# A change to a kernel

A Trainium2 kernel in Tile. Each change is traced through the code before it is run; then its result is given, and at the end why.

## The inputs

From the reference program:

~~~python
D_MODEL = 2048
BATCH = 1
SEQ = 256
DEPTH = 1
DEC_BATCH = 1
DEC_SEQ = 64
PAST_LEN = 128
CHUNK = 64
Q_BLOCK = 128
EPS = 1e-6
NEG = -1e30
N_BRANCH = 4
BRANCH_W = D_MODEL // 4
HEAD_D = 64
H_A = BRANCH_W // HEAD_D
H_B = BRANCH_W // HEAD_D
N_PREV_CHUNKS = 8
B_REACH = N_PREV_CHUNKS * CHUNK
REL_CLIP = 256
H_C = BRANCH_W // (2 * HEAD_D)
T5_BUCKETS = 32
T5_MAX_DIST = 512
H_D = BRANCH_W // HEAD_D
MLA_NOPE = 64
MLA_ROPE = 32
MLA_V = 64
Q_LORA = 3 * D_MODEL // 16
KV_LORA = D_MODEL // 16
ROPE_THETA = 10000.0
MLA_SCALE = (MLA_NOPE + MLA_ROPE) ** -0.5
IN_WIDTHS = (3 * BRANCH_W, 3 * BRANCH_W, 3 * BRANCH_W, Q_LORA + KV_LORA + MLA_ROPE,
             N_BRANCH * BRANCH_W, N_BRANCH * D_MODEL)
D_IN = sum(IN_WIDTHS)
SPLIT_POINTS = tuple(int(c) for c in np.cumsum(IN_WIDTHS)[:-1])
kernel_name = 'hybrid_streaming_encoder_step'
_first_inputs = setup_inputs
_narrow_inputs = setup_inputs
~~~

The reference program's inputs, by name, type and shape:

~~~text
x_prompt: float32 [1, 256, 2048]
x_sample: float32 [1, 64, 2048]
cache_sb_k: float32 [1, 1, 128, 8, 64]
cache_sb_v: float32 [1, 1, 128, 8, 64]
cache_band_k: float32 [1, 1, 128, 8, 64]
cache_band_v: float32 [1, 1, 128, 8, 64]
cache_diff_k: float32 [1, 1, 128, 4, 2, 64]
cache_diff_v: float32 [1, 1, 128, 4, 128]
cache_mla_ckv: float32 [1, 1, 128, 128]
cache_mla_krope: float32 [1, 1, 128, 32]
norm_pre: float32 [1, 2048]
norm_post: float32 [1, 2048]
w_in: float32 [1, 2048, 15392]
band_bias: float32 [1, 513, 8]
t5_table: float32 [32, 4]
diff_lambda: float32 [1, 4, 64]
diff_subln: float32 [1, 128]
mla_q_norm: float32 [1, 384]
mla_w_q_up: float32 [1, 384, 768]
mla_kv_norm: float32 [1, 128]
mla_w_kv_up: float32 [1, 128, 1024]
w_branch: float32 [1, 4, 512, 2048]
w_out: float32 [1, 2048, 2048]
~~~

## The kernel

This version passes the check below. Parts that the changes do not touch are left out, as marked.

~~~python
import math
from contextlib import ExitStack
import numpy as np
import concourse.bass as bass
import concourse.tile as tile
from concourse import mybir
from concourse._compat import with_exitstack
F32 = mybir.dt.float32
F32R = mybir.dt.float32r
AF = mybir.ActivationFunctionType
OP = mybir.AluOpType
AX = mybir.AxisListType
D = 2048
KC = D // 128
SP = 256
SS = 64
T = SP + SS
PAST = 128
EPS = 1e-6
NEG = -1e30
DIN = 15392
# ... lines 22 to 35 stand in the diff
    ce[:, C_MD:C_MD + 128] = i[:, None] < i[None, :]
    m = (i[:64, None] < i[None, :64]).astype(np.float32)
    ce[:64, C_MS:C_MS + 64] = m
    ce[:64, C_MS + 64:C_MS + 128] = m
    inv = np.float32(10000.0) ** (-np.arange(0, 32, 2, dtype=np.float32) / np.float32(32))
    pos = np.concatenate([np.arange(SP), PAST + np.arange(SS)]).astype(np.float32)
    ang = pos[None, :] * inv[:, None]
    cos, sin = np.cos(ang), np.sin(ang)
    for b in (0, 64):
        ce[b:b + 64, C_CS:C_CS + T] = np.concatenate([cos, cos, -sin, sin])
    rel = np.arange(384) - 255
    n = np.abs(rel)
    nf = np.maximum(n, 1).astype(np.float32)
    large = 8 + (np.log(nf / np.float32(8)) / np.float32(math.log(64.0)) * np.float32(8)).astype(np.int32)
    bucket = np.where(rel > 0, 16, 0) + np.where(n < 8, n, np.minimum(large, 15))
    ce[bucket, C_OH + np.arange(384)] = 1.0
    return cp, ce
@with_exitstack
def hybrid_streaming_kernel(ctx, tc, ins, outs):
    nc = tc.nc
    ctx.enter_context(tc.manual_schedule())
    PSUM = bass.MemoryType.PSUM
    def flat(ap, spec):
        return ap.rearrange(spec)
    x_p = flat(ins["x_prompt"], "b s d -> (b s) d")
    x_s = flat(ins["x_sample"], "b s d -> (b s) d")
# ... lines 62 to 64 left out
    w_qup = ins["w_qup"]
    w_kr = ins["w_kr"]
    w_kvup = flat(ins["mla_w_kv_up"], "l r e -> (l r) e")
    o_xp = flat(outs["xp"], "b s d -> (b s) d")
    o_xs = flat(outs["xs"], "b s d -> (b s) d")
    def rows(ap):
        names = "l b s" + "".join(" d%d" % i for i in range(len(ap.shape) - 3))
        tail = " ".join("d%d" % i for i in range(len(ap.shape) - 3))
        return ap.rearrange(f"{names} -> (l b s) ({tail})")
    O = {k: rows(v) for k, v in outs.items() if k not in ("xp", "xs")}
    CK = {"A": rows(ins["cache_sb_k"]), "B": rows(ins["cache_band_k"]), "C": rows(ins["cache_diff_k"])}
    CV = {"A": rows(ins["cache_sb_v"]), "B": rows(ins["cache_band_v"]), "C": rows(ins["cache_diff_v"])}
    c_ckv = rows(ins["cache_mla_ckv"])
    c_kr = rows(ins["cache_mla_krope"])
    OUTK = {"A": ("sb_k_p", "sb_k_s"), "B": ("band_k_p", "band_k_s"), "C": ("diff_k_p", "diff_k_s")}
    OUTV = {"A": ("sb_v_p", "sb_v_s"), "B": ("band_v_p", "band_v_s"), "C": ("diff_v_p", "diff_v_s")}
    cpool = ctx.enter_context(tc.tile_pool(name="cpool", bufs=1))
    wpool = ctx.enter_context(tc.tile_pool(name="wpool", bufs=1))
    xpool = ctx.enter_context(tc.tile_pool(name="xpool", bufs=1))
    sgpool = ctx.enter_context(tc.tile_pool(name="sgpool", bufs=1))
    dpool = ctx.enter_context(tc.tile_pool(name="dpool", bufs=1, space=bass.MemoryType.DRAM))
    psm = ctx.enter_context(tc.tile_pool(name="psm", bufs=2, space=PSUM))
    psa = ctx.enter_context(tc.tile_pool(name="psa", bufs=4, space=PSUM))
    def att():
        return psa.tile([128, 512], F32, name="att", tag="att", bufs=4)
# ... lines 90 to 113 stand in the diff
        r = rbc[rows, i:i + 1, cols]
        return r if n == 1 else r.to_broadcast([rows.stop - rows.start, n, w])
    def scaled(out, ps, n, i=0, rows=slice(0, 128), cols=slice(0, T)):
        nc.vector.tensor_tensor(out, ps, rb(n, i, rows, cols), op=OP.mult)
    NRAW, NHL = 4, 3
    units = []
    def std_unit(src, kn, cols, mm, post=None):
        units.append(dict(src=src, kn=kn, cols=cols, mm=mm, post=post))
    def emit_load(u):
        n = u["kn"] * u["cols"]
        raw = wpool.tile([128, 1024], F32, name="raw", tag="raw", bufs=NRAW)
        nc.sync.dma_start(raw[:, :n].rearrange("p (k c) -> p k c", k=u["kn"]),
                          u["src"].rearrange("(k p) c -> p k c", p=128))
        u["raw"] = raw
    def emit_split(u):
        n = u["kn"] * u["cols"]
        hi = wpool.tile([128, 1024], F32R, name="whi", tag="whi", bufs=NHL)
        raw = u["raw"][:, :n]
        if u.get("pack"):
            hl = hi.rearrange("p (k o c) -> p k o c", o=2, c=u["cols"])
            raw = raw.rearrange("p (k c) -> p k c", c=u["cols"])
            nc.scalar.activation(hl[:, :, 0, :], raw, AF.Copy)
# ... lines 136 to 145 left out
        nc.vector.tensor_tensor(l, raw, h.bitcast(F32), op=OP.subtract)
        u["hi"], u["lo"] = hi, lo
    def mm3(out, wh, wl, xh, xl, first, last):
        nc.tensor.matmul(out, wh, xh, start=first, stop=False)
        nc.tensor.matmul(out, wh, xl, start=False, stop=False)
        nc.tensor.matmul(out, wl, xh, start=False, stop=last)
    def group(wsrc, r0, c0, KN, xh, xl, post, x0=0, pers=4):
        box = {}
        def mk(j):
            def mm(u):
                if j == 0:
                    box["ps"] = psm.tile([128, 2, 512], F32, name="pm", tag="pm", bufs=2)
# ... lines 158 to 160 left out
                for kk in range(pers):
                    k = j * pers + kk
                    for m in range(2):
                        mm3(ps[:, m, :T], h[:, kk, m * 128:(m + 1) * 128], l[:, kk, m * 128:(m + 1) * 128],
                            xh()[:, x0 + k, :], xl()[:, x0 + k, :], k == 0, k == KN - 1)
            return mm
        for j in range(KN // pers):
            last = j == KN // pers - 1
            std_unit(wsrc[r0 + j * pers * 128:r0 + (j + 1) * pers * 128, c0:c0 + 256], pers, 256, mk(j),
                     (lambda: post(box["ps"])) if last else None)
    XH, XL = (lambda: xhi), (lambda: xlo)
# ... lines 172 to 184 stand in the diff
            except StopIteration:
                gens.remove(g)
    class Queue(list):
        def append(self, g):
            super().append([g, 0])
    light, heavy = Queue(), Queue()
    def defer(fn, n=2):
        later.append([slot[0] + n, fn])
    def run_background():
        for e in list(later):
            if e[0] <= slot[0]:
# ... lines 196 to 202 stand in the diff
        p1 = p1_ctx.enter_context(tc.tile_pool(name="p1", bufs=1))
        R["p1"] = p1
        ce = p1.tile([128, C_OH], F32, name="ce")
        nc.scalar.dma_start(ce, ins["ce"][:, 0:C_OH])
        oh = p1.tile([128, 384], F32, name="oh", tag="t2", bufs=2)
        nc.scalar.dma_start(oh, ins["ce"][:, C_OH:NCE])
        R["oh"] = oh
        R["ce"] = ce
        R["tri"] = ce[:, C_TRI:C_TRI + 128]
        mdz = p1.tile([128, 256], F32, name="mdz")
        nc.gpsimd.memset(mdz, 0.0)
        nc.gpsimd.memset(mdz[0:64, 192:256], NEG)
# ... lines 215 to 217 left out
        nc.scalar.dma_start(sm[:, 0:3], ins["mla_q_norm"].rearrange("l (k p) -> p (l k)", p=128))
        nc.scalar.dma_start(sm[:, 3:4], ins["mla_kv_norm"].rearrange("l (k p) -> p (l k)", p=128))
        nc.scalar.dma_start(sm[:, 4:5], ins["diff_subln"].rearrange("l (k p) -> p (l k)", p=128))
        dl = ins["diff_lambda"].rearrange("l i d -> (l i d)")
# ... lines 222 to 226 left out
        nc.scalar.dma_start(tab[0:32, :], ins["t5_table"])
        R["tab"] = tab
        scr = dpool.tile([128, 12, 384], F32, name="scr")
        R["scr"] = scr
        bb = ins["bb"]
# ... lines 232 to 237 stand in the diff
        nc.vector.tensor_tensor(pr, lv[:, :, 0, :], lv[:, :, 1, :], op=OP.mult)
        nc.vector.tensor_reduce(sm[:, 8:10], pr, axis=AX.X, op=OP.add)
        nc.scalar.activation(sm[:, 10:12], sm[:, 8:10], AF.Exp)
        nc.vector.tensor_tensor(sm[:, 12:13], sm[:, 11:12], sm[:, 10:11], op=OP.subtract)
        nc.vector.tensor_scalar(sm[:, 13:14], sm[:, 12:13], -LAM_INIT, None, op0=OP.add)
        nc.vector.memset(sm[:, 14:15], 1.0)
        nc.vector.tensor_copy(sm[64:128, 14:15], sm[64:128, 13:14])
        nc.vector.tensor_scalar(sm[:, 15:16], sm[:, 4:5], 1.0 - LAM_INIT, None, op0=OP.mult)
        yield
        ps = att()
        nc.tensor.matmul(ps[0:4, :384], R["tab"], R["oh"], start=True, stop=True)
# ... lines 249 to 255 left out
    def toeplitz(dst, h, c0, n, r=128):
        s = R["scr"][0, h]
        nc.gpsimd.dma_start(dst, bass.AP(tensor=s.tensor, offset=s.offset + 127 + c0,
                                         ap=[[12 * 384 - 1, r], [1, n]]))
    def load_bias(heads):
        p1 = R["p1"]
# ... lines 262 to 272 left out
    def copy_on(i, out, in_):
        if i % 2 == 0:
            nc.vector.tensor_copy(out, in_)
        else:
            nc.scalar.activation(out, in_, AF.Copy)
# ... lines 278 to 294 left out
        for (blk, dst, src, kr) in (
                (0, (0, 256), 0, 128), (1, (128, 256), 256, 128)):
# ... lines 297 to 314 left out
    def gate_post(n, m0):
        def post(ps):
            s = R["p1"].tile([128, 2, T], F32, name="sg1", tag="sg1", bufs=1)
            scaled(s, ps[:, :, :T], 2)
            fresh = not done.get(("o", n, m0)) and not done.get(("o", n, m0 + 1))
            if fresh:
                nc.scalar.activation(gate[:, n, m0:m0 + 2, :], s, AF.Silu)
            else:
                nc.scalar.activation(s, s, AF.Silu)
            for i in range(2):
                m = m0 + i
                if done.get(("o", n, m)):
                    nc.vector.tensor_tensor(gate[:, n, m, :], gate[:, n, m, :], s[:, i, :], op=OP.mult)
                elif not fresh:
                    nc.vector.tensor_copy(gate[:, n, m, :], s[:, i, :])
                done[("g", n, m)] = True
        return post
    def transposes_pt(z):
        p1 = R["p1"]
        zt = p1.tile([128, 1024], F32, name="zt", tag="t1", bufs=2)
        for j in range(2):
            tp = att()
            for b in range(3):
                nc.tensor.transpose(tp[:, b * 128:(b + 1) * 128], z[:, j * 384 + b * 128:j * 384 + (b + 1) * 128], ident)
            copy_on(j, zt[:, j * 384:(j + 1) * 384], tp[:, :384])
        tp = att()
        nc.tensor.transpose(tp[:, 0:128], z[:, 832:960], ident)
        nc.tensor.transpose(tp[:, 128:256], z[:, 768:896], ident)
        copy_on(1, zt[:, 768:1024], tp[:, 0:256])
# ... lines 344 to 353 stand in the diff
        z = p1.tile([128, 1024], F32, name="z", tag="t0", bufs=2)
        mx = p1.tile([128, 16], F32, name="mx", tag="mx", bufs=4)
        st = p1.tile([128, 16], F32, name="st", tag="st", bufs=4)
        S = [att(), att()]
        SSp = att()
        if kind == "D":
# ... lines 360 to 366 left out
            scale = MLA_SCALE
        else:
# ... lines 369 to 373 left out
            scale = 1.0
        softmax_front(S, SSp, bias, bsamp, scale, z, mx, st)
        yield 1
        rs = st[:, 8:13]
        nc.vector.reciprocal(rs, st[:, 0:5])
# ... lines 379 to 397 left out
        tp = att()
# ... lines 399 to 401 left out
        tp = att()
# ... lines 403 to 414 left out
        nc.vector.tensor_tensor(oc[:, 0, 256:320], oc[:, 0, 256:320], o[:, 320:384], op=OP.add)
        nc.scalar.activation(oc[:, 1, :], oc[:, 0, :], AF.Square)
        yield 2
        ps = att()
        nc.tensor.matmul(ps[:, :T], ones, oc[:, 1, :], start=True, stop=True)
        rnorm(oc[:, 2, :], ps[:, :T], 128)
        yield
        nc.vector.scalar_tensor_tensor(oc[:, 0, :], oc[:, 0, :], sm[:, 15:16], oc[:, 2, :], op0=OP.mult, op1=OP.mult)
        put(n, 2 * hf + p, oc[:, 0, :])
    def rnorm(dst, ss, n):
        nc.scalar.activation(dst, ss, AF.Sqrt, bias=eps, scale=1.0 / n)
        nc.vector.reciprocal(dst, dst)
    def attn_stick(n, hf, p, q, k, v):
        p1 = R["p1"]
        t0 = p1.tile([128, 1024], F32, name="a0", tag="t0", bufs=2)
        t1 = p1.tile([128, 1024], F32, name="a1", tag="t1", bufs=2)
        t2 = p1.tile([128, 1024], F32, name="a2", tag="t2", bufs=2)
        S = [att(), att(), att()]
# ... lines 433 to 436 left out
        nc.tensor.matmul(S[2][:, 0:128], k[:, p, 320:448], qblk(q, p), start=True, stop=True)
        nc.tensor.matmul(S[2][:, 128:256], k[:, p, 256:384], qblk(q, p), start=True, stop=True)
        rg = ((0, 384), (384, 768), (768, 1024))
# ... lines 440 to 446 stand in the diff
        nc.vector.tensor_tensor(t2, t2, t0, op=OP.add)
        nc.vector.tensor_tensor(t1, t1, t0, op=OP.subtract)
        def mask(t):
            d = t[:, 0:768].rearrange("p (j b c) -> p j b c", j=2, b=3)[:, :, 0:3:2, :]
            md = R["ce"][:, C_MD:C_MD + 128].rearrange("p (j b c) -> p j b c", j=1, b=1).to_broadcast([128, 2, 2, 128])
            nc.vector.tensor_tensor(d, d, md, op=OP.mult)
            nc.vector.tensor_tensor(t[:, 896:1024], t[:, 896:1024], R["ce"][:, C_MS:C_MS + 128], op=OP.mult)
        mask(t2)
        yield 2
        L = [att(), att(), att()]
        tri = R["tri"]
        for j in range(2):
            a = j * 384
            nc.tensor.matmul(L[j][:, 0:256], tri, t2[:, a:a + 256], start=True, stop=False)
            nc.tensor.matmul(L[j][:, 128:256], ones, t2[:, a + 256:a + 384], start=False, stop=True)
            nc.tensor.matmul(L[j][:, 256:384], tri, t2[:, a + 256:a + 384], start=True, stop=True)
        nc.tensor.matmul(L[2][:, 0:128], tri, t2[:, 768:896], start=True, stop=False)
        nc.tensor.matmul(L[2][:, 0:128], ones, t2[:, 896:1024], start=False, stop=True)
        nc.tensor.matmul(L[2][:, 128:256], tri, t2[:, 896:1024], start=True, stop=True)
# ... lines 466 to 468 left out
        yield
        mask(t1)
        yield 2
        pv64(t1, v, p * 128, n, 2 * hf + p, False)
    def half_branch(kind, n, hf, col):
        H = {}
        def post_q(ps):
# ... lines 476 to 480 left out
            scaled(q[0:64, :, 0:320], ps[0:64, :, :T], 2, 1, h0)
            scaled(q[64:128, :, 384:640], ps[64:128, :, 0:256], 2, 1, h1, slice(0, 256))
            scaled(q[64:128, :, 320:384], ps[64:128, :, 256:320], 2, 1, h1, slice(256, 320))
            H["q"] = q
            kp = p1.tile([128, 256], F32, name="kp", tag="kp", bufs=2)
            nc.gpsimd.dma_start(kp, CK[kind][:, hf * 256:hf * 256 + 256])
            H["kp"] = kp
        def post_k(ps):
            p1 = R["p1"]
            k = p1.tile([128, 2, 448], F32, name="k", tag="k", bufs=5)
            H["k"] = k
            scaled(k[:, :, 0:320], ps[:, :, :T], 2)
# ... lines 493 to 507 stand in the diff
                r0 = 64 if kind == "B" else 0
                nc.sync.dma_start(O[OUTK[kind][1]][r0:r0 + 64, c0:c0 + 256], kst[0:64, 2, :])
            defer(store)
            yield
            tp = att()
            for p in range(2):
                nc.tensor.transpose(tp[:, p * 128:(p + 1) * 128], H["kp"][:, p * 128:(p + 1) * 128], ident)
            nc.scalar.activation(k[:, :, 320:448], tp[:, 0:256].rearrange("p (a c) -> p a c", a=2), AF.Copy)
# ... lines 516 to 522 stand in the diff
            nc.gpsimd.dma_start(v[:, 2, :], CV[kind][:, hf * 256:hf * 256 + 256])
# ... lines 524 to 537 stand in the diff
                r0 = 64 if kind == "B" else 0
                nc.sync.dma_start(O[OUTV[kind][1]][r0:r0 + 64, c0:c0 + 256], v[0:64, 3, :])
            defer(store)
            for p in range(2):
                if kind == "A":
                    heavy.append(attn_stick(n, hf, p, H["q"], H["k"], v))
                elif kind == "B":
# ... lines 545 to 553 stand in the diff
        M["qd"] = p1.tile([128, 3, T], F32, name="qd", tag="t0", bufs=2)
        M["kvd"] = p1.tile([128, 3, T], F32, name="kvd", tag="t1", bufs=2)
        scaled(M["kvd"][:, 0:1, :], ps[:, 1:2, :T], 1)
        scaled(M["qd"][:, 2:3, :], ps[:, 0:1, :T], 1)
        nc.scalar.activation(M["kvd"][:, 1, :], M["kvd"][:, 0, :], AF.Square)
        cs = p1.tile([128, 160], F32, name="ckvst", tag="lvst")
        nc.gpsimd.dma_start(cs[:, 0:128], c_ckv)
        nc.gpsimd.dma_start(cs[:, 128:160], c_kr)
        M["cs"] = cs
        M["kr"] = sgpool.tile([96, 448], F32, name="kr", tag="sg", bufs=4)
        light.append(kv_norm())
    def kv_norm():
        p1 = R["p1"]
        yield 2
        kvd = M["kvd"]
        ps = att()
        nc.tensor.matmul(ps[:, :T], ones, kvd[:, 1, :], start=True, stop=True)
        rnorm(kvd[:, 2, :], ps[:, :T], 128)
        nc.vector.scalar_tensor_tensor(kvd[:, 0, :], kvd[:, 0, :], R["sm"][:, 3:4], kvd[:, 2, :], op0=OP.mult, op1=OP.mult)
        M["ch"] = sgpool.tile([128, 448], F32R, name="ch", tag="sg", bufs=4)
        M["cl"] = sgpool.tile([128, 448], F32R, name="cl", tag="sg", bufs=4)
        nc.scalar.activation(M["ch"][:, 0:T], kvd[:, 0, :], AF.Copy)
        nc.vector.tensor_tensor(M["cl"][:, 0:T], kvd[:, 0, :], M["ch"][:, 0:T].bitcast(F32), op=OP.subtract)
        yield
        tp = att()
        nc.tensor.transpose(tp[:, 0:128], M["cs"][:, 0:128], ident)
        nc.tensor.transpose(tp[0:32, 128:256], M["cs"][:, 128:160], ident)
# ... lines 581 to 583 left out
        nc.vector.tensor_tensor(M["cl"][:, T:448], pc, M["ch"][:, T:448].bitcast(F32), op=OP.subtract)
        nc.vector.tensor_copy(M["kr"][64:96, T:448], tp[0:32, 128:256])
        yield
        tp = att()
# ... lines 588 to 597 left out
    def post_d0(ps):
        p1 = R["p1"]
        qd = M["qd"]
        scaled(qd[:, 0:2, :], ps[:, :, :T], 2)
        sq = p1.tile([128, 3, T], F32, name="sq", tag="t2", bufs=2)
# ... lines 603 to 605 left out
    def q_norm():
        p1 = R["p1"]
        yield 2
        qd, sq = M["qd"], M["sq"]
        ps = att()
# ... lines 611 to 614 left out
        M["qh"] = p1.tile([128, 3, T], F32R, name="qh", tag="t1", bufs=2)
        M["ql"] = p1.tile([128, 3, T], F32R, name="ql", tag="t2", bufs=2)
# ... lines 617 to 620 left out
        nc.vector.tensor_tensor(M["ql"], qd, M["qh"].bitcast(F32), op=OP.subtract)
    def krope_units():
        box = {}
        def mk(j):
            def mm(u):
                if j == 0:
                    box["ps"] = psm.tile([128, 2, 512], F32, name="pm", tag="pm", bufs=2)
# ... lines 628 to 633 left out
            return mm
        def post():
            p1, ps, ce, kr = R["p1"], box["ps"], R["ce"], M["kr"]
            ka = p1.tile([96, 2, T], F32, name="ka", tag="rt", bufs=1)
            nc.scalar.activation(ka[0:64, 0, :], ps[64:128, 0, :T], AF.Copy)
            nc.vector.tensor_tensor(ka[0:64, 0, :], ka[0:64, 0, :], ps[0:64, 0, :T], op=OP.add)
            nc.vector.tensor_tensor(ka[0:64, 0, :], ka[0:64, 0, :], rbc[0:64, 0, :], op=OP.mult)
            nc.vector.tensor_tensor(kr[64:96, 0:T], ka[0:32, 0, :], ce[0:32, C_CS:C_CS + T], op=OP.mult)
            nc.vector.tensor_tensor(ka[64:96, 1, :], ka[32:64, 0, :], ce[32:64, C_CS:C_CS + T], op=OP.mult)
            nc.vector.tensor_tensor(kr[64:96, 0:T], kr[64:96, 0:T], ka[64:96, 1, :], op=OP.add)
            light.append(prep())
        def prep():
# ... lines 646 to 652 stand in the diff
            ks = p1.tile([128, 3, 32], F32, name="krst", tag="krst")
            nc.vector.tensor_copy(ks[:, 0:2, :], tp[:, 0:64].rearrange("p (a c) -> p a c", a=2))
            nc.vector.tensor_copy(ks[0:64, 2, :], tp[0:64, 64:96])
            def store():
                nc.sync.dma_start(O["krope_p"].rearrange("(t p) c -> p t c", p=128), ks[:, 0:2, :])
                nc.sync.dma_start(O["krope_s"], ks[0:64, 2, :])
            defer(store)
# ... lines 660 to 692 stand in the diff
            h = u["hi"][:, :768].rearrange("p (k c) -> p k c", c=256)
            l = u["lo"][:, :768].rearrange("p (k c) -> p k c", c=256)
            ps = psm.tile([128, 2, 512], F32, name="pm", tag="pm", bufs=2)
            box["ps"] = ps
            for j in range(2):
                for k in range(3):
                    mm3(ps[:, j, :T], h[:, k, j * 128:(j + 1) * 128], l[:, k, j * 128:(j + 1) * 128],
                        M["qh"][:, k, :], M["ql"][:, k, :], k == 0, k == 2)
        def post():
            p1, ps, ce = R["p1"], box["ps"], R["ce"]
            if p % 2 == 0:
                M["q"] = p1.tile([96, 4, T], F32, name="qm", tag="q", bufs=3)
            q = M["q"]
            i = 2 * (p % 2)
            c = ce[64:96, C_CS:C_CS + T].rearrange("p (o c) -> p o c", o=1).to_broadcast([32, 2, T])
            s = ce[96:128, C_CS:C_CS + T].rearrange("p (o c) -> p o c", o=1).to_broadcast([32, 2, T])
            t = p1.tile([96, 2, T], F32, name="rt", tag="rt", bufs=1)
            nc.scalar.activation(q[0:64, i:i + 2, :], ps[0:64, :, :T], AF.Copy)
# ... lines 711 to 740 stand in the diff
    SG = {}
    def merge_post(n):
        def post(ps):
            s = sgpool.tile([128, 2, T], F32, name="sg", tag="sg", bufs=4)
            scaled(s, ps[:, :, :T], 2)
            nc.scalar.activation(s, s, AF.Sigmoid)
            SG[n] = s
        return post
    def open_phase2():
        while light or heavy or later:
            slot[0] += 1
# ... lines 752 to 754 left out
        P2["ghi"] = pool.tile([128, 16, T], F32R, name="ghi")
        P2["glo"] = pool.tile([128, 16, T], F32R, name="glo")
        P2["yhi"] = pool.tile([128, 16, T], F32R, name="yhi")
        P2["ylo"] = pool.tile([128, 16, T], F32R, name="ylo")
        P2["pool"] = pool
    def split_gated(n):
        def fn():
            g = gate[:, n]
            h, l = P2["ghi"][:, 4 * n:4 * n + 4, :], P2["glo"][:, 4 * n:4 * n + 4, :]
# ... lines 764 to 767 left out
    def branch_post(i, n, dp):
        def post(ps):
            pool = P2["pool"]
            if i == 0:
                P2["acc"] = pool.tile([128, 2, T], F32, name="acc", tag="acc", bufs=2)
                nc.vector.tensor_tensor(P2["acc"], ps[:, :, :T], SG[n], op=OP.mult)
                return
            acc = P2["acc"]
# ... lines 776 to 778 left out
            if i == 3:
                yh, yl = P2["yhi"][:, 2 * dp:2 * dp + 2, :], P2["ylo"][:, 2 * dp:2 * dp + 2, :]
                nc.scalar.activation(yh, acc, AF.Copy)
                nc.vector.tensor_tensor(yl, acc, yh.bitcast(F32), op=OP.subtract)
        return post
    GH, GL = (lambda: P2["ghi"]), (lambda: P2["glo"])
    order = (3, 0, 1, 2)
    pre = {}
    for dp in range(8):
        def branch(i, n):
            group(w_br, n * 512, dp * 256, 4, GH, GL, branch_post(i, n, dp), x0=4 * n)
        if dp == 0:
            for n in order:
                win(COL_M + n * D, merge_post(n))
            base = len(units) - 4
            for i in range(4):
                pre[base + i] = ([open_phase2] if i == 0 else []) + [split_gated(order[i])]
            for i, n in enumerate(order):
                branch(i, n)
        else:
            for i, n in enumerate(order):
                win(COL_M + n * D + dp * 256, merge_post(n))
                branch(i, n)
    E = {}
# ... lines 803 to 814 stand in the diff
            yg = sgpool.tile([128, 2, T], F32, name="yg", tag="sg", bufs=4)
# ... lines 816 to 834 stand in the diff
                    yield
                    tr()
                light.append(gen())
        return post
    YH, YL = (lambda: P2["yhi"]), (lambda: P2["ylo"])
# ... lines 840 to 848 stand in the diff
        for k in range(4 * c, 4 * c + 4):
            tp = att()
            for t, n in TN:
                nc.tensor.transpose(tp[:, t * 128:t * 128 + n], xt[:n, t, k * 128:(k + 1) * 128], ident[:n, :n])
            nc.scalar.activation(xhi[:, k, :], tp[:, :T], AF.Copy, scale=npre[:, k:k + 1])
            nc.vector.scalar_tensor_tensor(xlo[:, k, :], tp[:, :T], npre[:, k:k + 1], xhi[:, k, :].bitcast(F32),
                                           op0=OP.mult, op1=OP.subtract)
    def x_stats():
        nc.scalar.activation(junk, xt[:, 0, :], AF.Square, accum_out=rstat[:, 0:1])
        nc.vector.scalar_tensor_tensor(junk[0:64], xt[0:64, 2, :], 1.0, xt[0:64, 2, :], op0=OP.mult, op1=OP.mult,
                                       accum_out=rstat[0:64, 2:3])
        nc.scalar.activation(junk, xt[:, 1, :], AF.Square, accum_out=rstat[:, 1:2])
        nc.scalar.activation(rstat[:, 3:5], rstat[:, 0:2], AF.Sqrt, bias=eps, scale=1.0 / D)
        nc.scalar.activation(rstat[0:64, 5:6], rstat[0:64, 2:3], AF.Sqrt, bias=eps[0:64], scale=1.0 / D)
        nc.vector.reciprocal(rstat[:, 3:5], rstat[:, 3:5])
        nc.vector.reciprocal(rstat[0:64, 5:6], rstat[0:64, 5:6])
    def x_rbc():
        tp = att()
        for t, n in TN:
            nc.tensor.transpose(tp[:, t * 128:t * 128 + n], rstat[:n, 3 + t:4 + t].to_broadcast([n, 128]), ident[:n, :n])
        nc.scalar.activation(rbc[:, 0, :], tp[:, :T], AF.Copy)
        nc.vector.tensor_scalar(rbc[:, 1, :], tp[:, :T], 0.125, None, op0=OP.mult)
        ppool_ctx.close()
        open_phase1()
        light.append(setup_small())
        nc.scalar.dma_start(O["band_k_s"][0:64, :], CK["B"][64:128, :])
# ... lines 875 to 881 stand in the diff
    for i, u in enumerate(units):
        slot[0] = i
        if i + NRAW - 1 < len(units):
            emit_load(units[i + NRAW - 1])
        for fn in pre.get(i, ()):
            fn()
        if i + AHEAD < len(units):
            emit_split(units[i + AHEAD])
        if i in before:
            before[i]()
# ... lines 892 to 918 stand in the diff
        "diff_lambda", "diff_subln", "mla_q_norm", "mla_kv_norm", "mla_w_kv_up", "w_branch", "w_out"]
_OUTS = [("xp", (1, SP, D)), ("xs", (1, SS, D)),
         ("sb_k_p", (1, 1, SP, 8, 64)), ("sb_v_p", (1, 1, SP, 8, 64)),
# ... lines 922 to 928 left out
def kernel(**inputs):
# ... lines 930 to 932 left out
    arrays = {n: np.ascontiguousarray(inputs[n]) for n in _INS}
    arrays["bb"] = np.ascontiguousarray(np.asarray(inputs["band_bias"])[0, 511:127:-1, :].T)
    wq = np.asarray(inputs["mla_w_q_up"])[0].reshape(384, 8, 96)
    arrays["w_qup"] = np.ascontiguousarray(np.concatenate([wq, wq[:, :, 80:96], wq[:, :, 64:80]], axis=2)).reshape(384, 1024)
    kr = np.asarray(inputs["w_in"])[0, :, COL_D + 512:COL_D + 544]
    arrays["w_kr"] = np.ascontiguousarray(np.concatenate([kr, kr[:, 16:32], kr[:, 0:16]], axis=1))
    arrays["cp"], arrays["ce"] = make_consts()
    feed, ins, outs = {}, {}, {}
    for n, a in arrays.items():
        feed[f"in_{n}"] = a
        ins[n] = nc.dram_tensor(f"in_{n}", a.shape, mybir.dt.from_np(a.dtype), kind="ExternalInput").ap()
    for n, s in _OUTS:
        outs[n] = nc.dram_tensor(f"out_{n}", s, F32, kind="ExternalOutput").ap()
# ... lines 946 to 949 left out
~~~

## The check

Each version is built for the chip and then run in the instruction-level simulator with its race detector on. The run must end, and the outputs must be finite and agree with the reference within bounds. A version can fail by a data race, a semaphore race, a deadlock, NaN or inf, wrong values, a read of memory that it has not written, or a refusal by the build. The simulator fills memory that was never written with NaN and refuses most reads of bytes that still belong to an earlier tile. Tile gives a tile its slot at its first write; tiles of one tag take their slots in the order in which the code first writes them, while other ready work may be reordered; a deadlock over slots is found when the kernel is built.

## Change 1, to the kernel above

~~~diff
--- before.py
+++ after.py
@@ -22,14 +22,12 @@
 COL_A, COL_B, COL_C, COL_D, COL_G, COL_M = 0, 1536, 3072, 4608, 5152, 7200
 MLA_SCALE = 96.0 ** -0.5
 LAM_INIT = 0.8 - 0.6 * math.exp(-0.0)
-C_ID, C_ONE = 0, 128
-NCP = 256
+NCP = 128
 C_TRI, C_MD, C_MS, C_CS, C_OH = 0, 128, 256, 384, 704
 NCE = 1088
 def make_consts():
     cp = np.zeros((128, NCP), np.float32)
-    cp[:, C_ID:C_ID + 128] = np.eye(128)
-    cp[:, C_ONE:C_ONE + 128] = 1.0
+    cp[:, 0:128] = np.eye(128)
     ce = np.zeros((128, NCE), np.float32)
     i = np.arange(128)
     ce[:, C_TRI:C_TRI + 128] = i[:, None] > i[None, :]
@@ -90,24 +88,25 @@
     ppool_ctx = ExitStack()
     ppool = ppool_ctx.enter_context(tc.tile_pool(name="ppool", bufs=1))
     xt = ppool.tile([128, 3, D], F32, name="xt")
-    for c in range(4):
+    ident = cpool.tile([128, NCP], F32, name="ident")
+    npre = cpool.tile([128, KC], F32, name="npre")
+    nc.sync.dma_start(ident, ins["cp"])
+    def load_x(c):
         cs = slice(c * 512, (c + 1) * 512)
-        nc.scalar.dma_start(xt[:, 0:2, cs], x_p[:, cs].rearrange("(t p) d -> p t d", p=128))
-        nc.scalar.dma_start(xt[0:64, 2, cs], x_s[:, cs])
-        if c == 0:
-            cst = cpool.tile([128, NCP], F32, name="cst")
-            nc.scalar.dma_start(cst, ins["cp"])
-            npre = cpool.tile([128, KC], F32, name="npre")
-            nc.scalar.dma_start(npre, ins["norm_pre"].rearrange("l (k p) -> p (l k)", p=128))
+        nc.sync.dma_start(xt[:, 0:2, cs], x_p[:, cs].rearrange("(t p) d -> p t d", p=128))
+        nc.sync.dma_start(xt[0:64, 2, cs], x_s[:, cs])
+    load_x(0)
+    nc.scalar.dma_start(npre, ins["norm_pre"].rearrange("l (k p) -> p (l k)", p=128))
     npost = cpool.tile([128, KC], F32, name="npost")
     nc.scalar.dma_start(npost, ins["norm_post"].rearrange("l (k p) -> p (l k)", p=128))
     eps = cpool.tile([128, 1], F32, name="eps")
     nc.gpsimd.memset(eps, EPS)
-    ident = cst[:, C_ID:C_ID + 128]
-    ones = cst[:, C_ONE:C_ONE + 128]
+    ones = cpool.tile([128, 128], F32, name="ones")
+    nc.gpsimd.memset(ones, 1.0)
     xhi = xpool.tile([128, KC, T], F32R, name="xhi", tag="xhi")
     xlo = xpool.tile([128, KC, T], F32R, name="xlo", tag="xlo")
     gate = xpool.tile([128, 4, 4, T], F32, name="gate", tag="gate")
+    rstat = cpool.tile([128, 8], F32, name="rstat")
     rbc = cpool.tile([128, 2, T], F32, name="rbc")
     def rb(n, i=0, rows=slice(0, 128), cols=slice(0, T)):
         w = cols.stop - cols.start
@@ -172,13 +171,14 @@
     def win(c0, post):
         group(w_in, 0, c0, KC, XH, XL, post)
     later = []
-    MAXH = 2
+    MAXH, STEPS = 2, 1
     slot = [0]
-    def step(gens, lim=None):
-        act = gens if lim is None else gens[:lim]
-        for g in list(act):
-            if g[1] > slot[0]:
+    def step(gens, active=None, steps=None):
+        n = 0
+        for g in list(gens if active is None else gens[:active]):
+            if g[1] > slot[0] or (steps and n == steps):
                 continue
+            n += 1
             try:
                 w = next(g[0])
                 g[1] = slot[0] + (w or 1)
@@ -196,7 +196,7 @@
                 later.remove(e)
                 e[1]()
         step(light)
-        step(heavy, MAXH)
+        step(heavy, MAXH, STEPS)
     R = {}
     p1_ctx = ExitStack()
     def open_phase1():
@@ -232,6 +232,7 @@
         nc.scalar.dma_start(scr[:, 0:8, :], bass.AP(tensor=bb.tensor, offset=bb.offset,
                                                     ap=[[0, 128], [384, 8], [1, 384]]))
     def setup_small():
+        yield 6
         sm, p1 = R["sm"], R["p1"]
         lv = R["lv"].rearrange("p (a b d) -> p a b d", a=2, b=2)
         pr = p1.tile([128, 2, 64], F32, name="lvp", tag="lvp")
@@ -344,10 +345,11 @@
         return zt
     def attn_softmax(kind, n, hf, p, q, k, v, bias_heads=None):
         p1 = R["p1"]
+        if kind == "D":
+            yield 2
         if bias_heads is not None:
             bp, bsamp = load_bias(bias_heads)
             bias = [bp[:, 0], bp[:, 1 if len(bias_heads) > 1 else 0]]
-            yield
         else:
             bias = [R["mdz"]] * 2
             bsamp = R["mdz"][:, 0:192]
@@ -440,7 +442,7 @@
         for s, (a, b) in zip(S, rg):
             nc.scalar.activation(t0[:, a:b], s[:, :b - a], AF.Abs)
             nc.vector.tensor_scalar(t1[:, a:b], s[:, :b - a], 0.0, None, op0=OP.min)
-            nc.vector.tensor_scalar(t2[:, a:b], s[:, :b - a], 0.0, None, op0=OP.max)
+            nc.scalar.activation(t2[:, a:b], s[:, :b - a], AF.Relu)
         nc.scalar.activation(t0, t0, AF.Exp, scale=-1.0)
         nc.scalar.activation(t0, t0, AF.Ln, bias=1.0)
         yield
@@ -493,15 +495,18 @@
             light.append(k_prep())
         def k_prep():
             p1, k = R["p1"], H["k"]
-            yield
+            yield 2
             kst = p1.tile([128, 3, 256], F32, name="kst", tag="kst", bufs=1)
+            tp = att()
+            for b in range(2):
+                for p in range(2):
+                    nc.tensor.transpose(tp[:, b * 256 + p * 128:b * 256 + p * 128 + 128], k[:, p, b * 128:(b + 1) * 128],
+                                        ident)
+            ts = att()
             for p in range(2):
-                tp = att()
-                for b in range(2):
-                    nc.tensor.transpose(tp[:, b * 128:(b + 1) * 128], k[:, p, b * 128:(b + 1) * 128], ident)
-                nc.tensor.transpose(tp[0:64, 256:384], k[:, p, 256:320], ident)
-                nc.vector.tensor_copy(kst[:, 0:2, p * 128:(p + 1) * 128], tp[:, 0:256].rearrange("p (a c) -> p a c", a=2))
-                nc.vector.tensor_copy(kst[0:64, 2, p * 128:(p + 1) * 128], tp[0:64, 256:384])
+                nc.tensor.transpose(ts[0:64, p * 128:(p + 1) * 128], k[:, p, 256:320], ident)
+            nc.vector.tensor_copy(kst[:, 0:2, :], tp.rearrange("p (a c) -> p a c", a=2))
+            nc.scalar.activation(kst[0:64, 2, :], ts[0:64, 0:256], AF.Copy)
             c0 = hf * 256
             def store():
                 nc.sync.dma_start(O[OUTK[kind][0]][:, c0:c0 + 256].rearrange("(t p) c -> p t c", p=128), kst[:, 0:2, :])
@@ -516,7 +521,7 @@
         def post_v(ps):
             p1 = R["p1"]
             vt = p1.tile([128, 2, T], F32, name="vt", tag="vt", bufs=1)
-            scaled(vt, ps[:, :, :T], 2)
+            nc.scalar.activation(vt, ps[:, :, :T], AF.Copy)
             v = p1.tile([128, 4, 256], F32, name="v", tag="v", bufs=3)
             H["v"] = v
             nc.gpsimd.memset(v[64:128, 3, :], 0.0)
@@ -524,14 +529,18 @@
             light.append(v_prep(vt))
         def v_prep(vt):
             v = H["v"]
-            yield
+            yield 2
+            tp = att()
+            for b in range(2):
+                for p in range(2):
+                    nc.tensor.transpose(tp[:, b * 256 + p * 128:b * 256 + p * 128 + 128], vt[:, p, b * 128:(b + 1) * 128],
+                                        ident)
+            ts = att()
             for p in range(2):
-                tp = att()
-                for b in range(2):
-                    nc.tensor.transpose(tp[:, b * 128:(b + 1) * 128], vt[:, p, b * 128:(b + 1) * 128], ident)
-                nc.tensor.transpose(tp[0:64, 256:384], vt[:, p, 256:320], ident)
-                nc.vector.tensor_copy(v[:, 0:2, p * 128:(p + 1) * 128], tp[:, 0:256].rearrange("p (a c) -> p a c", a=2))
-                nc.vector.tensor_copy(v[0:64, 3, p * 128:(p + 1) * 128], tp[0:64, 256:384])
+                nc.tensor.transpose(ts[0:64, p * 128:(p + 1) * 128], vt[:, p, 256:320], ident)
+            for b in range(2):
+                nc.scalar.activation(v[:, b, :], tp[:, b * 256:(b + 1) * 256], AF.Copy, scale=rstat[:, 3 + b:4 + b])
+            nc.scalar.activation(v[0:64, 3, :], ts[0:64, 0:256], AF.Copy, scale=rstat[0:64, 5:6])
             c0 = hf * 256
             def store():
                 nc.sync.dma_start(O[OUTV[kind][0]][:, c0:c0 + 256].rearrange("(t p) c -> p t c", p=128), v[:, 0:2, :])
@@ -545,9 +554,8 @@
                     heavy.append(attn_softmax("B", n, hf, p, H["q"], H["k"], v, [4 * hf + 2 * p, 4 * hf + 2 * p + 1]))
                 else:
                     heavy.append(attn_softmax("C", n, hf, p, H["q"], H["k"], v, [8 + 2 * hf + p]))
-        win(col + hf * 256, post_q)
-        win(col + 512 + hf * 256, post_k)
-        win(col + 1024 + hf * 256, post_v)
+        return [lambda: win(col + hf * 256, post_q), lambda: win(col + 512 + hf * 256, post_k),
+                lambda: win(col + 1024 + hf * 256, post_v)]
     M = {}
     def post_d1(ps):
         p1 = R["p1"]
@@ -646,7 +654,7 @@
             p1 = R["p1"]
             yield 2
             tp = att()
-            idn = cst[64:96, C_ID + 64:C_ID + 96]
+            idn = ident[64:96, 64:96]
             for b in range(2):
                 nc.tensor.transpose(tp[:, b * 32:(b + 1) * 32], M["kr"][64:96, b * 128:(b + 1) * 128], idn)
             nc.tensor.transpose(tp[0:64, 64:96], M["kr"][64:96, 256:320], idn)
@@ -660,33 +668,35 @@
         for j in range(2):
             units.append(dict(src=w_kr[j * 1024:(j + 1) * 1024, :], kn=8, cols=64, mm=mk(j),
                               post=post if j == 1 else None, pack=True))
-    def kv_unit():
+    def kv_unit(hf):
         def mm(u):
             p1 = R["p1"]
             h, l = u["hi"], u["lo"]
             ch, cl = M["ch"], M["cl"]
-            M["k"] = []
-            for p in range(0, 4, 2):
-                ps = psm.tile([128, 2, 512], F32, name="pm", tag="pm", bufs=2)
-                for i in range(2):
-                    a = (p + i) * 128
-                    mm3(ps[:, i, :448], h[:, a:a + 128], l[:, a:a + 128], ch, cl, True, True)
-                for i in range(2):
-                    k = p1.tile([96, 2, 448], F32, name="kd", tag="k", bufs=5)
-                    M["k"].append(k)
-                    nc.vector.tensor_copy(k[0:64, 0, :], ps[0:64, i, :448])
-                    nc.scalar.activation(k[0:64, 1, :], ps[64:128, i, :448], AF.Copy)
-                    nc.gpsimd.tensor_copy(k[64:96],
-                                          M["kr"][64:96].rearrange("p (o c) -> p o c", o=1).to_broadcast([32, 2, 448]))
-            M["v"] = [p1.tile([128, 4, 256], F32, name="v", tag="v", bufs=3) for _ in range(2)]
-            for v in M["v"]:
-                nc.gpsimd.memset(v[64:128, 3, :], 0.0)
-            for t, (a, n, blk) in enumerate(((0, 128, 0), (128, 128, 1), (256, 64, 3), (320, 128, 2))):
-                ps = att()
-                mm3(ps[:n, :], ch[:, a:a + n], cl[:, a:a + n], h[:, 512:], l[:, 512:], True, True)
-                for i in range(2):
-                    copy_on(i + t, M["v"][i][:n, blk, :], ps[:n, i * 256:(i + 1) * 256])
-        units.append(dict(src=w_kvup, kn=1, cols=1024, mm=mm, post=None, perm=True))
+            ps = psm.tile([128, 2, 512], F32, name="pm", tag="pm", bufs=2)
+            for i in range(2):
+                a = i * 128
+                mm3(ps[:, i, :448], h[:, a:a + 128], l[:, a:a + 128], ch, cl, True, True)
+            v = p1.tile([128, 4, 256], F32, name="v", tag="v", bufs=3)
+            M["v", hf] = v
+            nc.gpsimd.memset(v[64:128, 3, :], 0.0)
+            pv = [att(), att()]
+            TT = ((0, 128, 0), (128, 128, 1), (320, 128, 2), (256, 64, 3))
+            for t, (a, n, blk) in enumerate(TT):
+                mm3(pv[t // 2][:n, (t % 2) * 256:(t % 2) * 256 + 256], ch[:, a:a + n], cl[:, a:a + n], h[:, 256:512],
+                    l[:, 256:512], True, True)
+            nc.scalar.activation(v[:, 0:2, :], pv[0].rearrange("p (a c) -> p a c", a=2), AF.Copy)
+            for i in range(2):
+                k = p1.tile([96, 2, 448], F32, name="kd", tag="k", bufs=5)
+                M["k", 2 * hf + i] = k
+                nc.vector.tensor_copy(k[0:64, 0, :], ps[0:64, i, :448])
+                nc.scalar.activation(k[0:64, 1, :], ps[64:128, i, :448], AF.Copy)
+            nc.vector.tensor_copy(v[:, 2, :], pv[1][:, 0:256])
+            nc.vector.tensor_copy(v[0:64, 3, :], pv[1][0:64, 256:512])
+            for i in range(2):
+                nc.vector.tensor_copy(M["k", 2 * hf + i][64:96],
+                                      M["kr"][64:96].rearrange("p (o c) -> p o c", o=1).to_broadcast([32, 2, 448]))
+        units.append(dict(src=w_kvup[:, hf * 512:(hf + 1) * 512], kn=1, cols=512, mm=mm, post=None, perm=True))
     def q_unit(p):
         box = {}
         def mm(u):
@@ -711,30 +721,39 @@
             nc.vector.tensor_tensor(q[64:96, i:i + 2, :], ps[64:96, :, :T], c, op=OP.mult)
             nc.vector.tensor_tensor(t[64:96], ps[96:128, :, :T], s, op=OP.mult)
             nc.vector.tensor_tensor(q[64:96, i:i + 2, :], q[64:96, i:i + 2, :], t[64:96], op=OP.add)
-            heavy.append(attn_softmax("D", 3, p // 2, p % 2, q, M["k"][p], M["v"][p // 2]))
+            heavy.append(attn_softmax("D", 3, p // 2, p % 2, q, M["k", p], M["v", p // 2]))
         units.append(dict(src=w_qup[:, p * 256:(p + 1) * 256], kn=3, cols=256, mm=mm, post=post))
     win(COL_D + 256, post_d1)
     win(COL_D, post_d0)
     krope_units()
-    nA = len(units)
-    half_branch("A", 0, 0, COL_A)
-    tail = units[nA + 6:]
-    del units[nA + 6:]
-    kv_unit()
-    for p in range(4):
-        q_unit(p)
-    units.extend(tail)
-    half_branch("A", 0, 1, COL_A)
-    for hf in range(2):
-        half_branch("B", 1, hf, COL_B)
-    for n in (3, 0):
-        for m in range(2):
-            win(COL_G + n * 512 + m * 256, gate_post(n, 2 * m))
-    for hf in range(2):
-        half_branch("C", 2, hf, COL_C)
-    for n in (1, 2):
-        for m in range(2):
-            win(COL_G + n * 512 + m * 256, gate_post(n, 2 * m))
+    def gates(n, m):
+        win(COL_G + n * 512 + m * 256, gate_post(n, 2 * m))
+    aq, ak, av = half_branch("A", 0, 0, COL_A)
+    aq()
+    kv_unit(0)
+    ak()
+    kv_unit(1)
+    q_unit(0)
+    av()
+    q_unit(1)
+    gates(3, 0)
+    q_unit(2)
+    gates(3, 1)
+    q_unit(3)
+    for f in half_branch("A", 0, 1, COL_A) + half_branch("B", 1, 0, COL_B):
+        f()
+    gates(0, 0)
+    for f in half_branch("B", 1, 1, COL_B):
+        f()
+    gates(0, 1)
+    for f in half_branch("C", 2, 0, COL_C):
+        f()
+    gates(1, 0)
+    for f in half_branch("C", 2, 1, COL_C):
+        f()
+    gates(1, 1)
+    for m in range(2):
+        gates(2, m)
     n_phase1 = len(units)
     P2 = {}
     p2_ctx = ExitStack()
@@ -803,12 +822,14 @@
     def open_phase3():
         ytp = xpool.tile([128, 2, D], F32, name="ytp", tag="xhi")
         xrp = xpool.tile([128, 2, D], F32, name="xrp", tag="xlo")
-        gs = xpool.tile([64, 2, D], F32, name="gs", tag="gate")
-        E["y"] = [ytp[:, 0], ytp[:, 1], gs[:, 0]]
-        E["x"] = [xrp[:, 0], xrp[:, 1], gs[:, 1]]
+        gs = xpool.tile([128, 2, 1024], F32, name="gs", tag="gate")
+        E["y"], E["ys"] = ytp, gs[:, 0]
+        E["x"], E["xs"] = xrp, gs[:, 1]
         nc.sync.dma_start(xrp, x_p.rearrange("(t p) d -> p t d", p=128))
-        nc.sync.dma_start(gs[:, 1], x_s)
-        E["acc"] = P2["pool"].tile([128, 2, T], F32, name="sacc", tag="sacc")
+        for h in range(2):
+            nc.sync.dma_start(gs[64 * h:64 * h + 64, 1], x_s[:, h * 1024:(h + 1) * 1024])
+        E["acc"] = P2["pool"].tile([128, T], F32, name="sacc", tag="sacc")
+        E["fin"] = P2["pool"].tile([128, 8], F32, name="fin", tag="fin")
     def out_post(g):
         def post(ps):
             pool = P2["pool"]
@@ -816,19 +837,26 @@
             sq = pool.tile([128, 2, T], F32, name="ysq", tag="yt", bufs=2)
             for i in range(2):
                 nc.vector.tensor_scalar(yg[:, i, :], ps[:, i, :T], npost[:, 2 * g + i:2 * g + i + 1], None, op0=OP.mult)
+            nc.scalar.activation(sq, ps[:, :, :T], AF.Square)
             if g == 0:
-                nc.scalar.activation(E["acc"], ps[:, :, :T], AF.Square)
+                nc.vector.tensor_tensor(E["acc"], sq[:, 0, :], sq[:, 1, :], op=OP.add)
             else:
-                nc.scalar.activation(sq, ps[:, :, :T], AF.Square)
-                nc.vector.tensor_tensor(E["acc"], E["acc"], sq, op=OP.add)
+                for i in range(2):
+                    nc.vector.tensor_tensor(E["acc"], E["acc"], sq[:, i, :], op=OP.add)
+            if g == 6:
+                nc.scalar.activation(E["fin"][:, 6:7], eps, AF.Sqrt)
             def tr():
+                e = 2 * g
+                for t in range(2):
+                    tp = att()
+                    for i in range(2):
+                        nc.tensor.transpose(tp[:, i * 128:(i + 1) * 128], yg[:, i, t * 128:(t + 1) * 128], ident)
+                    nc.scalar.activation(E["y"][:, t, e * 128:(e + 2) * 128], tp[:, 0:256], AF.Copy)
+                tp = att()
                 for i in range(2):
-                    e = 2 * g + i
-                    for t in range(3):
-                        n = 128 if t < 2 else 64
-                        tp = att()
-                        nc.tensor.transpose(tp[:n, 0:128], yg[:, i, t * 128:t * 128 + n], ident)
-                        copy_on(t, E["y"][t][:, e * 128:(e + 1) * 128], tp[:n, 0:128])
+                    nc.tensor.transpose(tp[0:64, i * 128:(i + 1) * 128], yg[:, i, 256:320], ident)
+                r, c = (0, e) if e < 8 else (64, e - 8)
+                nc.scalar.activation(E["ys"][r:r + 64, c * 128:(c + 2) * 128], tp[0:64, 0:256], AF.Copy)
             E["tr"] = tr
             if g < 7:
                 def gen():
@@ -840,9 +868,12 @@
     pre[len(units)] = [open_phase3]
     for g in range(8):
         group(w_out, 0, g * 256, KC, YH, YL, out_post(g))
-    for i in range(NRAW - 1):
-        emit_load(units[i])
-    rstat = cpool.tile([128, 8], F32, name="rstat")
+    emit_load(units[0])
+    load_x(1)
+    emit_load(units[1])
+    load_x(2)
+    load_x(3)
+    emit_load(units[2])
     junk = ppool.tile([128, D], F32, name="junk")
     TN = ((0, 128), (1, 128), (2, 64))
     def x_chunk(c):
@@ -875,7 +906,8 @@
         nc.scalar.dma_start(O["band_v_s"][0:64, :], CV["B"][64:128, :])
     x_chunk(0)
     before = {0: lambda: x_chunk(1), 1: lambda: x_chunk(2), 2: lambda: x_chunk(3), 3: x_stats}
-    after = {3: x_rbc}
+    after = {5: x_rbc}
+    late_post = {3: 5}
     AHEAD = 2
     for i in range(AHEAD):
         emit_split(units[i])
@@ -892,27 +924,33 @@
         u["mm"](u)
         if i in after:
             after[i]()
-        if u["post"]:
+        if u["post"] and i not in late_post:
             u["post"]()
+        for j, at in late_post.items():
+            if at == i:
+                units[j]["post"]()
         run_background()
     E["tr"]()
-    fin = P2["pool"].tile([128, 8], F32, name="fin")
-    sqa = E["acc"]
-    nc.vector.tensor_tensor(sqa[:, 0, :], sqa[:, 0, :], sqa[:, 1, :], op=OP.add)
-    for t in range(3):
-        n = 128 if t < 2 else 64
-        ps = att()
-        nc.tensor.matmul(ps[:n, 0:2], sqa[:, 0, t * 128:t * 128 + n], ones[:, 0:2], start=True, stop=True)
-        nc.scalar.activation(fin[:n, t:t + 1], ps[:n, 0:1], AF.Sqrt, bias=eps[:n], scale=1.0 / D)
-        nc.vector.reciprocal(fin[:n, t:t + 1], fin[:n, t:t + 1])
-    for t in range(3):
-        n = 128 if t < 2 else 64
-        dst = o_xp[t * 128:(t + 1) * 128, :] if t < 2 else o_xs
+    fin, acc = E["fin"], E["acc"]
+    ps = att()
+    for t in range(2):
+        nc.tensor.matmul(ps[:, 2 * t:2 * t + 2], acc[:, t * 128:(t + 1) * 128], ones[:, 0:2], start=True, stop=True)
+    for h in range(2):
+        nc.tensor.matmul(ps[64 * h:64 * h + 64, 4:6], acc[:, 256:320], ones[:, 0:2], start=True, stop=True)
+    nc.scalar.activation(fin[:, 0:6], ps[:, 0:6], AF.Sqrt, bias=eps, scale=1.0 / D)
+    nc.vector.reciprocal(fin[:, 0:6], fin[:, 0:6])
+    for t in range(2):
         for c in range(2):
             a, b = c * 1024, (c + 1) * 1024
-            y, xr = E["y"][t][:n, a:b], E["x"][t][:n, a:b]
-            nc.vector.scalar_tensor_tensor(y, y, fin[:n, t:t + 1], xr, op0=OP.mult, op1=OP.add)
-            nc.sync.dma_start(dst[:, a:b], y)
+            y = E["y"][:, t, a:b]
+            nc.vector.scalar_tensor_tensor(y, y, fin[:, 2 * t:2 * t + 1], E["x"][:, t, a:b], op0=OP.mult, op1=OP.add)
+            nc.sync.dma_start(o_xp[t * 128:(t + 1) * 128, a:b], y)
+    for c in range(2):
+        a, b = c * 512, (c + 1) * 512
+        y = E["ys"][:, a:b]
+        nc.vector.scalar_tensor_tensor(y, y, fin[:, 4:5], E["xs"][:, a:b], op0=OP.mult, op1=OP.add)
+        for h in range(2):
+            nc.sync.dma_start(o_xs[:, h * 1024 + a:h * 1024 + b], y[64 * h:64 * h + 64])
     p2_ctx.close()
 _INS = ["x_prompt", "x_sample", "cache_sb_k", "cache_sb_v", "cache_band_k", "cache_band_v", "cache_diff_k",
         "cache_diff_v", "cache_mla_ckv", "cache_mla_krope", "norm_pre", "norm_post", "w_in", "t5_table",
~~~

### Trace

1. Hunks in order.
- Constants: `cp` shrinks to 128 columns; `ident` is DMAed and `ones` is memset.
- Loads: `load_x(c)` moves x onto the sync queue; `rstat` is allocated earlier, in `cpool`.
- Background: `step(heavy, MAXH, STEPS)` allows one heavy step per slot.
- `setup_small` starts with `yield 6`; `attn_softmax` yields differently; `t2` is made by Relu on ScalarE.
- `k_prep`/`v_prep`: two PSUM tiles each; v is scaled by `rstat` after the transpose.
- `half_branch` returns lambdas, `kv_unit(hf)` is split in two, and the units are reordered.
- Phase 3: `gs` becomes [128,2,1024], `acc` becomes [128,T], `fin` comes early.
- Start: `after = {5: x_rbc}`, `late_post = {3: 5}`. Tail: new final norm.

2. Unit numbers, at four units per 16-chunk group: d1 0-3, d0 4-7, krope 8-9, aq 10-13, kv_unit(0) 14, ak 15-18, kv_unit(1) 19, q_unit(0) 20, av 21-24, q_unit(1) 25, gates(3,0) 26-29, q_unit(2) 30, gates(3,1) 31-34, q_unit(3) 35, then A half 1 from 36.

3. Does `post_d1` meet `R["p1"]` and `rbc` in time? At i=5 `after[5]` runs `x_rbc`, which writes `rbc` and calls `open_phase1()`. The `late_post` loop then calls `units[3]["post"]()`. Its PSUM tile is held over units 0-5, d0's is the second, and krope's third `pm` comes at unit 8. Two buffers are enough.

4. Are `ch`, `cl`, `kr` and the q operands ready? `kv_norm` is appended at slot 5: its first step yields 2, slot 7 writes columns 0:T, slot 8 the cache columns. krope's post at 9 writes `kr[64:96, 0:T]`. kv_unit(0) at 14 is later. `q_norm` starts at 7 and resumes at 9, before 20. `M["k", p]` for p=0..3 exists after unit 19, and q_unit(2) comes at 30.

5. kv_unit contents. `pv[0]` takes 128-row token blocks at columns 0:256 and 256:512. The second group's start flag clears bits but not data (the PSUM page of the Trainium skill), and the first group is already complete, so its sums stay. `pv[1][0:64, 256:512]` holds the 64 sample rows, and only those are read. The `perm` branch of `emit_split` is in left-out lines, so its handling of 512 columns cannot be checked.

6. v scaling. `vt` is now unscaled. After the transpose, tokens lie on partitions, and `rstat[:, 3+b]` and `rstat[0:64, 5:6]` hold reciprocals of those tokens' RMS from `x_stats`, ahead of unit 3's matmuls. The factor equals the old `rbc` column.

7. Slots for `q`, `k`, `v` with one heavy step per slot. `q` has three buffers: post_q at 13, qm at 20, qm at 30, and the fourth at 39. S matmuls read q early in each generator, so D0's and both A generators' reads fall well before 39. The `v` tiles come at 14, 19, 24 and 47. About 27 slots serve D0, A0, A1, D1 at roughly five steps each, although the softmax generators' later yields are partly left out. These appear to fit.

8. What does `yield 6` hold? `x_rbc` appends `setup_small` at slot 5. Its first step in slot 5 stops at once and it resumes at 11. Until then its reads of `R["lv"]` (`tensor_tensor(pr, lv...)`), and of `R["oh"]` in slot 12, are not issued. Before the change the reads came at slots 3 and 4. Which tags do these tiles hold?

9. `oh` is tag `t2`, bufs=2: `oh`, then `sq` at slot 7, then `ql` in `q_norm` from slot 9. `ql` needs a slot while `oh` is still held to slot 12. `sq` is an input to `q_norm` and its visible use comes before `ql`; with slots given from a free pool, `ql` can take its slot. This closes if no left-out line reads `sq` later.

10. `cs = p1.tile([128, 160], F32, name="ckvst", tag="lvst")` gives no bufs, so the pool's bufs=1 holds. The tag is not the tile's own name, so another tile may carry it. `R["lv"]` is allocated in lines 222 to 226, left out; "lvst" fits it, though the lines cannot be read.

11. Suppose `lv` is that tile. The first write of `cs` is `nc.gpsimd.dma_start(cs[:, 0:128], c_ckv)` at slot 5, which needs `lv` released. `lv` is released after the VectorE `pr` instruction of slot 11. At slot 8 `nc.tensor.transpose(tp[:, 0:128], M["cs"][:, 0:128], ident)` waits for that DMA, and VectorE's `cl[:, T:448]` subtract and `kr[64:96, T:448]` copy wait for the transposes.

12. Those VectorE instructions come in slot 8, ahead of `pr` in slot 11. The kernel sets `tc.manual_schedule()`. If that keeps each engine's code order, VectorE waits on TensorE, TensorE on the DMA, the DMA on the release, and the release on VectorE: a cycle. Before the change `pr` was issued at slot 3, before any reader of `cs`, so no cycle stood. If the scheduler may lift `pr` forward, it escapes.

13. Tail. `tr` puts e<8 in rows 0:64 and e>=8 in 64:128, matching `o_xs[:, h * 1024 + a:...]`. `ps[:, 0:6]` is fully written: columns 0:4 over 128 rows, 4:6 by two 64-row matmuls. `fin[:, 0:6]` is written before use. `gs` needs 8 KiB against `gate`'s 20 KiB.

14. `k_prep` fills `tp` with 512 columns, one bank, and reads `ts[0:64, 0:256]`, all written. In `gate_post` the fresh path covers gates(3,0) at 29 if D0 and D1 are unfinished; otherwise the multiply and copy branches do.

15. Weighing. The data paths examined close. The delay of `setup_small` past `kv_norm` leaves the single `lvst` slot held by what is very likely `lv`, with its release queued behind instructions that need it. That would be found at build as a slot cycle. The doubt lies in the unseen tag of `lv` and in the scheduler's freedom to reorder. The forecast is a deadlock, with passing as the close alternative.

Verdict before the run: it deadlocks (chance of passing: 41 in 100).

### Result

The version deadlocked.

~~~text
DeadlockException: Deadlock detected!
Tile v_2132 (needed by I-2133, InstMemset from kernel.py::527) is waiting for a slot of tag 'v' (without tag= or offset=, a tile's tag is its name) of pool 'p1' (bufs=3); all of that tag's slots are held by v_1152, v_762, v_925.
Tile zt_1463 (needed by I-1473, InstActivation from kernel.py::278) is waiting for a slot of tag 't1' of pool 'p1' (bufs=2); all of that tag's slots are held by a1_1410, qh_617.
Tile raw_1601 (needed by I-1602, InstDMACopy from kernel.py::124) is waiting for a slot of tag 'raw' (without tag= or offset=, a tile's tag is its name) of pool 'wpool' (bufs=4); all of that tag's slots are held by raw_1432, raw_1478, raw_1512, raw_1552.
If the tiles on a line above must be live at the same time, raise bufs= for their tag or give some of them another tag.
  line 984, in kernel: with tile.TileContext(nc) as tc:
~~~

## Trying a fix

The message has VectorE's and ScalarE's tile `zt_1463` waiting for tag `t1`, whose two slots hold `a1_1410` and `qh_617`. The `v_2132` and `raw_1601` lines are likely later stalls behind it. Change 1 spreads the q units over 20, 25, 30 and 35, so `qh` stays live until `q_unit(3)` at 35. Meanwhile `MAXH` = 2 lets an `attn_stick` keep `a1` over its yields while a "D" generator asks for `zt`: three tiles, two slots. The copy into `zt` precedes, in code order, what would end `a1` and `qh`. Until `q_unit(3)` has issued, only one heavy generator may be open. This mends `t1`, keeps the spread order and costs no SBUF, unlike more buffers.

~~~diff
--- before.py
+++ after.py
@@ -197,5 +197,5 @@
                 e[1]()
         step(light)
-        step(heavy, MAXH, STEPS)
+        step(heavy, MAXH if slot[0] >= q_end else 1, STEPS)
     R = {}
     p1_ctx = ExitStack()
@@ -741,4 +741,5 @@
     gates(3, 1)
     q_unit(3)
+    q_end = len(units) - 1
     for f in half_branch("A", 0, 1, COL_A) + half_branch("B", 1, 0, COL_B):
         f()
~~~

Through slot 34 one open generator adds one tile to `qh` on `t1` and at most one to `ql` on `t2`. At slot 35 the last q matmuls precede `run_background`, so two may open again. The risk is backlog: `q` is wanted at 39 and 51, `v` at 47 and 59. D0 and D1 should end near 35 and both A generators near 46, though left-out yields make this an estimate. A hidden numerical fault remains possible; passing is favoured. Chance of passing: 77 in 100.

The patched version passed the check.

The pass bears out the shortage on `t1`; the patched version was not run on a chip. The cap cures it, giving up overlap between heavy generators before slot 35, even at steps that hold no `t1` tile. "VectorE's and ScalarE's tile" is not in the message: its line names one InstActivation, and VectorE comes from `copy_on`. The "D" generator's call of `transposes_pt` stands in left-out lines. The message has no `t2` line, and no run tested that tag alone.

## Why change 1 failed

The deciding rule is in the check's text: a tile gets its slot at its first write, and tiles of one tag are first written in code order, so a third live tile on a tag of two waits for readers coded behind it, and the build locks when those readers cannot go ahead of it. Before the change the four q units ran together ahead of the rest of the first A half, so no `attn_stick` generator existed while `qh` lived.

On a chip. The build stops while the instructions are being ordered, so no program exists and nothing reaches a chip.

The trace in hindsight. Right outcome by a wrong cause. The decision rested on steps 8 and 10 to 12, taken up again in step 15, with the `lvst` tag guessed from left-out lines. The cycle of step 12 is not borne out: the message has no `lvst` line, and the patched version keeps `yield 6`, so the order that the trace feared stands there harmlessly.

Step 7's "These appear to fit" holds for the tags it names, whose bufs the patched version keeps, but it missed the deadlock: it named `q`, `k` and `v`, gave the slots of `q` and `v` only, and left out `t1`. Its count of roughly five steps rested, for the softmax generators, on left-out yields.

The unit numbers of step 2 recount correctly. Step 9's doubt about `oh` on `t2` did no harm: the patched version leaves `oh` there and passes.

To carry over. When a change stretches the life of a tile (here `qh`, to the last q_unit) count each shared tag's live tiles at each first write in code order, interleaved generators included, against bufs, not only the tags of the tiles moved.
